# A change to a kernel

A Trainium2 kernel in raw Bass. Each change is traced through the code before it is run; then its result is given, and at the end why.

## The inputs

From the reference program:

~~~python
D_MODEL = 1024
BATCH = 1
SEQ = 256
DEPTH = 2
N_MIXERS = 3
BLOCK = 128
RMS_EPS = 1e-6
SWA_HEADS = 16
SWA_KV_HEADS = 2
SWA_HEAD_DIM = 64
SWA_WINDOW = 128
REL_BUCKETS = 32
REL_MAX_DIST = 128
SB_HEADS = 16
SB_HEAD_DIM = 64
MLA_HEADS = 16
MLA_NOPE_DIM = 64
MLA_ROPE_DIM = 32
MLA_V_DIM = 64
MLA_Q_RANK = 384
MLA_KV_RANK = 256
ROPE_THETA = 10000.0
FFN_DIM = 2816
N_EXPERTS = 8
TOP_K = 2
EXPERT_DIM = 3584
kernel_name = 'hybrid_swa_stickbreak_mla_moe_trunk'
_drawn_inputs = setup_inputs
def setup_inputs(seed: int = 0) -> dict:
    key = jax.random.key(seed)
    ks = jax.random.split(key, 24)
    f32 = jnp.float32
    nA, nB, nC = _n_layers_of(0), _n_layers_of(1), _n_layers_of(2)
    n_dense, n_moe = len(range(0, DEPTH, 2)), len(range(1, DEPTH, 2))
    def w(k, shape, fan_in):
        return jax.random.normal(k, shape, f32) * (fan_in ** -0.5)
    def gain(k, shape):
        return 1.0 + 0.02 * jax.random.normal(k, shape, f32)
    qkv_a = (SWA_HEADS + 2 * SWA_KV_HEADS) * SWA_HEAD_DIM
    mla_down = MLA_Q_RANK + MLA_KV_RANK + MLA_ROPE_DIM
    return {
        'x': jax.random.normal(ks[0], (BATCH, SEQ, D_MODEL), f32),
        'rel_bias': 0.5 * jax.random.normal(ks[1], (REL_BUCKETS, SWA_HEADS), f32),
        'attn_norm': gain(ks[2], (DEPTH, D_MODEL)),
        'ffn_norm': gain(ks[3], (DEPTH, D_MODEL)),
        'final_norm': gain(ks[4], (D_MODEL,)),
        'swa_w_qkv': w(ks[5], (nA, D_MODEL, qkv_a), D_MODEL),
        'swa_b_qkv': 0.02 * jax.random.normal(ks[6], (nA, qkv_a), f32),
        'swa_sinks': 0.5 * jax.random.normal(ks[7], (nA, SWA_HEADS), f32),
        'swa_w_o': w(ks[8], (nA, SWA_HEADS * SWA_HEAD_DIM, D_MODEL), SWA_HEADS * SWA_HEAD_DIM),
        'sb_w_qkv': w(ks[9], (nB, D_MODEL, 3 * SB_HEADS * SB_HEAD_DIM), D_MODEL),
        'sb_w_o': w(ks[10], (nB, SB_HEADS * SB_HEAD_DIM, D_MODEL), SB_HEADS * SB_HEAD_DIM),
        'mla_w_down': w(ks[11], (nC, D_MODEL, mla_down), D_MODEL),
        'mla_q_norm': gain(ks[12], (nC, MLA_Q_RANK)),
        'mla_w_uq': w(ks[13], (nC, MLA_Q_RANK, MLA_HEADS * (MLA_NOPE_DIM + MLA_ROPE_DIM)), MLA_Q_RANK),
        'mla_kv_norm': gain(ks[14], (nC, MLA_KV_RANK)),
        'mla_w_ukv': w(ks[15], (nC, MLA_KV_RANK, MLA_HEADS * (MLA_NOPE_DIM + MLA_V_DIM)), MLA_KV_RANK),
        'mla_w_o': w(ks[16], (nC, MLA_HEADS * MLA_V_DIM, D_MODEL), MLA_HEADS * MLA_V_DIM),
        'ffn_w_gate': w(ks[17], (n_dense, D_MODEL, FFN_DIM), D_MODEL),
        'ffn_w_up': w(ks[18], (n_dense, D_MODEL, FFN_DIM), D_MODEL),
        'ffn_w_down': w(ks[19], (n_dense, FFN_DIM, D_MODEL), FFN_DIM),
        'moe_router': w(ks[20], (n_moe, D_MODEL, N_EXPERTS), D_MODEL),
        'moe_w_gate': w(ks[21], (n_moe, N_EXPERTS, D_MODEL, EXPERT_DIM), D_MODEL),
        'moe_w_up': w(ks[22], (n_moe, N_EXPERTS, D_MODEL, EXPERT_DIM), D_MODEL),
        'moe_w_down': w(ks[23], (n_moe, N_EXPERTS, EXPERT_DIM, D_MODEL), EXPERT_DIM),
    }
def setup_inputs(seed=0):
    import zlib
    import numpy as np
    out = dict(_drawn_inputs(seed))
    spreads = {}
    factors = {'final_norm': 2.872, 'swa_sinks': 5.349}
    for name, (base, spread) in spreads.items():
        noise = np.random.default_rng([zlib.crc32(name.encode()), seed]).standard_normal(out[name].shape)
        drawn = base * np.exp(spread * noise) if base else spread * noise
        out[name] = __import__('jax').numpy.asarray(drawn.astype(out[name].dtype))
    for name, factor in factors.items():
        out[name] = (out[name] * factor).astype(out[name].dtype)
    return out
~~~

## The kernel

This version passes the check below. Parts that the changes do not touch are left out, as marked.

~~~python
from contextlib import ExitStack
import numpy as np
import concourse.bass as bass
from concourse import mybir
F32 = mybir.dt.float32
F32R = mybir.dt.float32r
I32 = mybir.dt.int32
U32 = mybir.dt.uint32
ALU = mybir.AluOpType
ACT = mybir.ActivationFunctionType
AX = mybir.AxisListType
P = 128
SEQ, D = 256, 1024
TB = SEQ // P
DT = D // P
HALF = 512
DH = D // HALF
H, HD = 16, 64
FT = H * HD // P
KV = 2
WINDOW = 128
GROUP = 4
# ... lines 23 to 25 left out
E, EDIM = 8, 3584
BT = HALF // P
QUAD = 32
GROUPS = P // QUAD
CHUNKS = 3
CAP = CHUNKS * QUAD
SPAN = EDIM // GROUPS
BLOCKS = EDIM // P
TURNS = BLOCKS // 2
PART = SPAN // 2
SPAN_TILES = SPAN // P
OUT = D // GROUPS
FILL_ORDER = (0, 1, 8, 9, 2, 3, 4, 5, 6, 7)
SLOTS = len(FILL_ORDER)
AREA_SLOTS = 4
SLOT = EDIM
LOADS = 2 * DT + 2 * GROUPS
LIGHT = (1, 3, 5, 7)
LIGHT_CHUNKS = 2
LIGHT_CAP = LIGHT_CHUNKS * QUAD
HEAVY_BEFORE = E - len(LIGHT)
RANKS = [LIGHT.index(n) + HEAVY_BEFORE if n in LIGHT else n - sum(m < n for m in LIGHT) for n in range(E)]
BEFORE_LOOP = E - 2
PASSES = 1 + -(-(SEQ - LIGHT_CAP) // LIGHT_CAP)
# ... lines 50 to 55 stand in the diff
    return i * light + HEAVY_BEFORE * (heavy - light)
QKV_TILES = (H + 2 * KV) * HD // P
OTHERS = QKV_TILES + 2 * DT
EPS = 1e-6
SCALE = HD ** -0.5
# ... lines 61 to 64 left out
NORM_ORDER = [(tb, dh) for dh in range(DH) for tb in range(TB)]
HALF_T = DT // 2
RAW = 7
SPLIT = 3
FFN_BLOCKS = -(-FFN_TILES // BT)
def block_order(blocks):
    order = []
# ... lines 72 to 76 left out
        kind, b = name[1:]
        return kind != "down" and b < FFN_BLOCKS - 1 and (kind, b) != ("gate", 0)
    return name in (("q1", 1), ("k1", 0), ("k1", 1))
def unit_ends():
    ends, at = [], {}
    def add(name, *keys):
        at[name] = len(ends)
# ... lines 84 to 87 left out
    for kind, b in block_order(FFN_BLOCKS):
# ... lines 89 to 107 left out
    kind = LOAD_ENDS[m]
# ... lines 109 to 111 left out
def parted(i):
    return not isinstance(i, int) or i >= E - 1
# ... lines 114 to 130 left out
C_IDENT, C_TRI, C_BEFORE, C_FLIP, C_IOTA = 0, P, 2 * P, 3 * P, 4 * P
# ... lines 132 to 147 left out
    for tb in range(TB):
# ... lines 149 to 164 left out
class Uses:
    def __init__(self):
        self.at, self.fills, self.frees, self.next = {}, [0] * 8, [0] * 8, 0
    def use(self, key, bank=None, counted=True):
        if bank is None:
            bank = self.next
            self.next = (bank + 1) % 8
        self.at[key] = (bank, self.fills[bank], self.frees[bank])
# ... lines 173 to 188 left out
        for half in range(2):
            u.use(("s1", g, half), banks[half])
        for half in range(2):
            u.use(("s0", g, half), banks[2 + half])
    def swa_transposes(g, banks):
        for t, bank in enumerate(banks):
# ... lines 195 to 205 left out
    for tb, bank in enumerate((4, 5)):
        u.use(("wo0", 0, tb), bank)
    u.use(("oT0", 1), 6)
    for tb, bank in enumerate((2, 7)):
# ... lines 210 to 215 left out
        for j, bank in enumerate(banks):
# ... lines 217 to 220 left out
        for kind in ("gate", "up"):
# ... lines 222 to 228 left out
    for tb in range(TB):
        for dh in range(DH):
# ... lines 231 to 234 left out
    for j, bank in ((2, 6), (3, 2)):
# ... lines 236 to 242 left out
        for half in range(2):
            u.use(("z", b, half), 2 * (b % 2) + half)
    for vh in range(2):
        for tb in range(TB):
# ... lines 247 to 249 left out
    for dh in range(DH):
        for tb in range(TB):
# ... lines 252 to 260 left out
    for kind in ("g", "u"):
# ... lines 262 to 265 left out
    for part in range(2):
# ... lines 267 to 274 left out
USES, FILLS, FREES = plan()
# ... lines 276 to 283 left out
    return (key if isinstance(key, str) else key[0]) in IN_LOOP
class Steps:
    def __init__(self, engine, sem):
        self.engine, self.sem, self.n, self.i, self.each = engine, sem, 0, None, 0
# ... lines 288 to 290 left out
    def settle(self):
        self.engine.wait_ge(self.sem, self.n if self.i is None else self.i * self.each + self.n)
# ... lines 293 to 300 left out
def build(nc, a):
    ctx = ExitStack()
    with ctx:
        def sb(name, shape, dt=F32):
            return ctx.enter_context(nc.sbuf_tensor(name, shape, dt))
# ... lines 306 to 313 left out
        work = free_later[:, TB * D + 4096:TB * D + 4096 + 4608]
# ... lines 315 to 321 left out
        columns = sb("columns", [P, OTHERS])
# ... lines 323 to 330 left out
        w0 = 2 * KV * HD
# ... lines 332 to 353 left out
        order_rank = sb("order_rank", [P, E])
        item_expert = sb("item_expert", [P, E], I32)
        pcol = sb("pcol", [P, TB, 1])
        top = sb("top", [P, TB, E])
# ... lines 358 to 366 stand in the diff
        with nc.sbuf_tensor("split_area", [P, split_size + input_size + 6 * HALF], F32R) as split_area:
            pass
        late_area = sb("late_area", [P, split_size + input_size + 6 * HALF])
        def place_of(area, n):
# ... lines 371 to 374 left out
        inT = split_area[:, split_size:split_size + input_size].rearrange("p (a t s) -> p a t s", a=2, t=DT)
# ... lines 376 to 379 left out
        slots = ([raw_area[:, n * SLOT:(n + 1) * SLOT] for n in range(AREA_SLOTS)]
                 + [late_area[:, n * pitch:n * pitch + SLOT] for n in range(AREA_SLOTS)]
                 + [free_later[:, n * SLOT:(n + 1) * SLOT] for n in range(2)])
        spare = [late_area[:, n * pitch + SLOT:(n + 1) * pitch] for n in range(AREA_SLOTS)]
# ... lines 384 to 389 left out
        before = consts[:, C_BEFORE:C_BEFORE + P]
        flip = consts[:, C_FLIP:C_FLIP + P]
        iota = consts[:, C_IOTA:C_IOTA + SEQ]
# ... lines 393 to 401 left out
        w0 = split_size + input_size
# ... lines 403 to 406 left out
        w0 = (2 * TB + 2) * E * E
# ... lines 408 to 418 left out
        w0 = 3 * P * GROUP
        score = [area.rearrange("p (a k) -> p a k", a=GROUP) for area in
                 (early_h[:, :, :].rearrange("p t d -> p (t d)")[:, 0:w0], work[:, 0:w0], work[:, w0:2 * w0])]
        probs = work[:, 2 * w0:3 * w0]
# ... lines 423 to 428 left out
        soft = [pair(work, 4 + n) for n in range(2)]
        stick = ([pair(early_h[:, :, :].rearrange("p t d -> p (t d)"), n) for n in range(2)] + [pair(work, n) for n in range(4)]
                 + soft)
        fail_high = [pair(hid, 2 * n) for n in range(2)]
        fail_low = [pair(hid, 2 * n + 1) for n in range(2)]
        f_silu = work[:, 0:2 * HALF]
        f_prod = work[:, 2 * HALF:4 * HALF]
        f_gate = work[:, 4 * HALF:6 * HALF]
# ... lines 437 to 451 stand in the diff
        last_rows_full = sem("last_rows_full")
        loads_used = sem("loads_used")
        scattered = sem("scattered")
        hidden_ready = sem("hidden_ready")
        x_added = sem("x_added")
        place_back_ready = sem("place_back_ready")
# ... lines 458 to 522 left out
        def begin(pe, key, i=None):
            b, _, n = USES[key]
            if looped(key):
                pe.wait_ge(psum_free[b], ahead_of(i, FREES[b], LIGHT_FREES[b]) + (n - none_back(b, i)))
            elif n > 0:
                pe.wait_ge(psum_free[b], n)
            return bank[:, b, :]
        def filled(ins, key):
            ins.then_inc(psum_full[USES[key][0]], 1)
        def full(eng, key, i=None):
            b, n, _ = USES[key]
            eng.wait_ge(psum_full[b], ahead_of(i, FILLS[b], LIGHT_FILLS[b]) + (n + 1 - none_back(b, i)) if looped(key) else n + 1)
            return bank[:, b, :]
        def freed(ins, key):
            ins.then_inc(psum_free[USES[key][0]], 1)
        def taken(eng, key, i=None):
            b, _, n = USES[key]
            eng.wait_ge(psum_free[b], ahead_of(i, FREES[b], LIGHT_FREES[b]) + (n + 1 - none_back(b, i)) if looped(key) else n + 1)
# ... lines 541 to 552 left out
        for kind in ("gate", "up"):
            for n in range(2):
                narrow[AT[("ffn", kind, FFN_BLOCKS - 1)] + n] = FFN - (FFN_BLOCKS - 1) * HALF
        def make_high(act, n):
# ... lines 557 to 561 left out
            nc.scalar.copy(high[n % SPLIT][:, :, 0:c], raw[r][:, :, 0:c]).then_inc(high_done, 1)
        def make_high_halves(act, n):
            r, c = n % RAW, narrow.get(n, HALF)
            act.wait_ge(raw_full[r], 16)
            for part, signal in ((0, half_high), (1, high_done)):
                tiles = slice(part * HALF_T // 2, (part + 1) * HALF_T // 2)
                nc.scalar.copy(high[n % SPLIT][:, tiles, 0:c], raw[r][:, tiles, 0:c]).then_inc(signal, 1)
        def make_low_halves(dve, n, halves):
            r, c = n % RAW, narrow.get(n, HALF)
            for part, made, signal in ((0, half_high, half_low), (1, high_done, low_done)):
                dve.wait_ge(made, halves if part == 0 else n + 1)
                tiles = slice(part * HALF_T // 2, (part + 1) * HALF_T // 2)
                nc.vector.tensor_tensor(low[n % SPLIT][:, tiles, 0:c], raw[r][:, tiles, 0:c],
                                        high[n % SPLIT][:, tiles, 0:c].bitcast(F32), ALU.subtract).then_inc(signal, 1)
# ... lines 576 to 580 left out
        def make_low_half(dve, n, part):
            dve.wait_ge(high_done, n + 1)
            tiles = slice(part * HALF_T // 2, (part + 1) * HALF_T // 2)
            ins = nc.vector.tensor_tensor(low[n % SPLIT][:, tiles, :], raw[n % RAW][:, tiles, :],
                                          high[n % SPLIT][:, tiles, :].bitcast(F32), ALU.subtract)
            if part == 1:
# ... lines 587 to 593 left out
        def by_rows(slot):
            return slot[:, :, :].rearrange("p (t c) n -> p t (c n)", c=DH)
        def probabilities(engine, g):
            s = score[g % 3]
            for tb, c0, c1 in ((1, 0, 2 * P), (0, 2 * P, 3 * P)):
                inv = inverse[:, g % 3, tb, :].unsqueeze(2).to_broadcast([P, GROUP, c1 - c0])
# ... lines 600 to 608 stand in the diff
        @block.sync
        def _(sp):
            for tb in range(TB):
                sp.dma_start(x[:, tb, :], a["x"][0, tb * P:(tb + 1) * P, :]).then_inc(x_loaded[tb], 16)
# ... lines 613 to 616 left out
            def row_half(n, w, k, c0, c1):
                r0 = k * HALF_T * P
                load(n, raw[n % RAW][:, :, 0:c1 - c0],
                     w[r0:r0 + HALF_T * P, c0:c1].rearrange("(t p) n -> p t n", p=P))
            def columns(n, w, c0, c1):
                for k in range(2):
                    row_half(n + k, w, k, c0, c1)
# ... lines 624 to 634 left out
            def rows(n, w, r0, r1):
# ... lines 636 to 671 left out
            def expert_loads(e, i):
                for m in range(LOADS):
# ... lines 674 to 685 left out
                    c0 = (m - 2 * DT) * SLOT
                    if m == LOADS - 1 and parted(i):
                        sp.dma_start(slot[:, 0:SLOT - D], w[:, c0:c0 + SLOT - D]).then_inc(arrived, 16)
                        sp.dma_start(slot[:, SLOT - D:SLOT], w[:, c0 + SLOT - D:c0 + SLOT]).then_inc(last_rows_full, 16)
                        continue
                    sp.dma_start(slot, w[:, c0:c0 + SLOT]).then_inc(arrived, 16)
# ... lines 692 to 703 left out
            for tb in range(TB):
                for dh in range(DH):
                    if (tb, dh) == (1, 1):
                        sp.wait_ge(half_scaled, 1)
                    else:
                        sp.wait_ge(h_ready, TB * GROUPS * (len(NORMS) - 1 - LATE) + DH * tb + dh + 1)
                    cols = slice(dh * HALF, (dh + 1) * HALF)
                    sp.dma_start(a["out"][0, tb * P:(tb + 1) * P, cols], h[:, tb, cols]).then_inc(stored, 16)
            sp.wait_ge(stored, 16 * TB * DH)
        @block.gpsimd
        def _(pool):
# ... lines 715 to 726 left out
            pool.dma_start(kv_bias[:, :], a["swa_b_qkv"][0:1, H * HD:].to_broadcast([P, 2 * KV * HD])).then_inc(kv_bias_loaded, 16)
# ... lines 728 to 743 left out
            nc.gpsimd.tensor_tensor(router[:, :, 0:E], router[:, :, 0:E],
                                    gains[3].unsqueeze(2).to_broadcast([P, DT, E]), ALU.mult).then_inc(router_ready, 1)
# ... lines 746 to 752 left out
        def _(act):
            def load_gain(k):
                name, layer = NORMS[k]
                row = a[name].rearrange("(o d) -> o d", o=1) if layer is None else a[name][layer:layer + 1]
                act.dma_start(gain_row[:, :], row.to_broadcast([P, D])).then_inc(gain_loaded, 16)
# ... lines 758 to 809 left out
            def input_part_high(name, j):
                b = full(act, (name, j))
                nc.scalar.copy(inT_high[:, 2 * j:2 * j + 2, :].rearrange("p t s -> p (t s)"), b).then_inc(input_high_ready, 1)
# ... lines 813 to 884 left out
            act.dma_start(final_gain[:, :], a["final_norm"].rearrange("(o d) -> o d", o=1).to_broadcast([P, D])).then_inc(
                final_gain_loaded, 16)
            def ffn_high(b):
                cols = 2 * HALF if b < FFN_BLOCKS - 1 else HALF
# ... lines 889 to 896 left out
                nc.scalar.copy(hidden(b)[0], f_prod[:, 0:cols]).then_inc(f_high_ready, 1)
            for kind, b in block_order(FFN_BLOCKS):
                if kind == "gate" and whole_depth(("ffn", kind, b)):
                    for c in range(2):
                        split_to(AT[("ffn", kind, b)] + c + SPLIT)
                        act.wait_ge(gate_scaled, 2 * (b - 1) + c + 1)
                        cols = slice(c * HALF, (c + 1) * HALF)
                        nc.scalar.activation(f_silu[:, cols], f_gate[:, cols], ACT.Silu).then_inc(silu_done, 1)
                    continue
                split_to(end(("ffn", kind, b)) + (1 if (kind, b) == ("down", FFN_BLOCKS - 1) else SPLIT - 1))
                if kind == "gate":
                    for c in range(2 if b < FFN_BLOCKS - 1 else 1):
                        taken(act, ("fg", b, c))
                        cols = slice(c * HALF, (c + 1) * HALF)
                        nc.scalar.activation(f_silu[:, cols], f_gate[:, cols], ACT.Silu).then_inc(silu_done, 1)
# ... lines 912 to 957 left out
            def routed_part(j):
                b = full(act, ("xT", j))
                freed(nc.scalar.copy(routed[:, 2 * j:2 * j + 2, :].rearrange("p t s -> p (t s)"), b), ("xT", j))
            norm(3, added("wo1"), lambda: (routed_part(1), routed_part(3)))
            nc.scalar.preload_act_table(ACT.Exp)
            act.wait_ge(gap_ready, 1)
# ... lines 964 to 982 stand in the diff
                item(n)
            act.wait_ge(items_ready, 1)
            items = act.value_load(n_items[0:1, 0:1], min_val=E, max_val=PASSES * E)
            with act.Fori(E - 1, items) as i:
# ... lines 987 to 989 left out
            for tb in range(TB):
                for dh in range(DH):
                    act.wait_ge(x_added, tb * DH + dh + 1)
# ... lines 993 to 996 left out
            nc.scalar.mul(h[:, 1, HALF:D], x_gained[1], rstd[:, k, 1:2]).then_inc(half_scaled, 1)
        @block.vector
        def _(dve):
# ... lines 1000 to 1006 left out
            def add_to_x(key, tb, dh, i=None, scale=None):
                b = full(dve, key, i)
                part = x[:, tb, dh * HALF:(dh + 1) * HALF]
# ... lines 1010 to 1018 left out
            def norm(k, name=None, unit=None):
                def sum_of_halves(tb, sums):
                    dve.wait_ge(sumsq_ready, sums)
                    V.tensor_tensor(total_sq[:, tb:tb + 1], sumsq[:, tb, 0:1], sumsq[:, tb, 1:2],
                                    ALU.add).then_inc(total_sq_ready, 1)
# ... lines 1024 to 1029 left out
                def scaled(tb, quarters=range(GROUPS)):
                    for q in quarters:
                        rows, gain = [v.rearrange("p (t q f) -> p q t f", q=GROUPS, f=QUAD)[:, q, :, :]
# ... lines 1033 to 1059 left out
            def input_part_low(name, j):
                inputs[0] += 1
                dve.wait_ge(input_high_ready, inputs[0])
                part = slice(2 * j, 2 * j + 2)
# ... lines 1064 to 1074 left out
            def row_scales(k, unit=None):
                dve.wait_ge(sumsq_ready, TB * DH * (k + 1))
                V.tensor_tensor(total_sq[:, :], sumsq[:, :, 0], sumsq[:, :, 1], ALU.add).then_inc(total_sq_ready, TB)
# ... lines 1078 to 1090 left out
            def late_norm(k, name, unit, early, scales=(None, None)):
                def add(dh, tb):
# ... lines 1093 to 1141 left out
            freed(V.tensor_copy(columns[:, :], b[:, 0:OTHERS]), "columns")
# ... lines 1143 to 1230 left out
            for kind, b in block_order(FFN_BLOCKS):
                if whole_depth(("ffn", kind, b)):
                    for c in range(2):
# ... lines 1234 to 1239 left out
                        else:
# ... lines 1241 to 1244 left out
                            V.tensor_tensor(f_prod[:, cols], f_silu[:, cols], f_up[:, cols], ALU.mult).then_inc(prod_ready, 1)
# ... lines 1246 to 1257 left out
                if kind == "up":
                    for c in range(2 if b < FFN_BLOCKS - 1 else 1):
# ... lines 1260 to 1263 left out
                        cols = slice(c * HALF, (c + 1) * HALF)
# ... lines 1265 to 1291 left out
            def clamp(b):
# ... lines 1293 to 1296 left out
                V.tensor_scalar(soft[b % 2], bank[:, lo:lo + 2, 0:3 * P], SOFT_TOP, None, ALU.min).then_inc(clamped_ready, 1)
            def soft_plus(b):
                lo = 2 * (b % 2)
                dve.wait_ge(soft_ready, b + 1)
                V.tensor_tensor(soft[b % 2], bank[:, lo:lo + 2, 0:3 * P], soft[b % 2], ALU.max).then_inc(fail_ready, 1)
# ... lines 1302 to 1372 left out
            V.tensor_tensor(R[6], R[1], R[4], ALU.add).then_inc(picks_ready, 1)
# ... lines 1374 to 1381 left out
            def at_pass(n):
                return slice(n % E, n % E + 1) if isinstance(n, int) else bass.ds(n & (E - 1), 1)
            def choose(e):
                steps.mark(V.tensor_copy(pcol[:, :, :], posm[:, :, e]))
                steps.settle()
                for tb in range(TB):
                    ins = V.tensor_scalar(place[:, tb, :], iota[:, 1:CAP + 1], pcol[:, tb, :], None, ALU.is_equal)
# ... lines 1389 to 1391 left out
            def choose_weights(e):
                weights_of(comb[:, :, e])
            def slots_spread():
                steps.settle()
# ... lines 1396 to 1417 stand in the diff
                here = posm[:, :, at_pass(i)]
                steps.mark(V.tensor_scalar(here, here, -float(chunks(i) * QUAD), None, ALU.add))
                choose(at_pass(i + 1))
                choose_weights(at_pass(i + 1))
                p = full(dve, "next", i)
# ... lines 1423 to 1443 stand in the diff
                                     order_key[:, :].unsqueeze(2).to_broadcast([P, E, E]), ALU.is_gt))
                link(V.tensor_reduce(order_rank[:, :], item_at[:, :, :], axis=AX.X, op=ALU.add))
                link(V.tensor_tensor(item_at[:, :, :], order_rank[:, :].unsqueeze(1).to_broadcast([P, E, E]),
                                     rank_row.unsqueeze(2).to_broadcast([P, E, E]), ALU.is_equal))
                rows = [P, 2 * TB + 2, E, E]
                link(V.tensor_tensor(item_parts[:, :, :, :], by_expert[:, :, :].unsqueeze(2).to_broadcast(rows),
                                     item_at[:, :, :].unsqueeze(1).to_broadcast(rows), ALU.mult))
                link(V.tensor_reduce(by_item[:, :, :], item_parts[:, :, :, :], axis=AX.X, op=ALU.add))
# ... lines 1452 to 1457 left out
                link(V.tensor_reduce(crowd[:, PASSES + 1:PASSES + 2], crowd[:, 1:PASSES + 1], axis=AX.X, op=ALU.add))
                V.tensor_copy(n_items[:, 0:1], crowd[:, PASSES + 1:PASSES + 2])
                V.tensor_scalar(n_items[:, 1:2], crowd[:, PASSES + 1:PASSES + 2], -float(BEFORE_LOOP), None,
                                ALU.add).then_inc(items_ready, 1)
# ... lines 1462 to 1470 left out
            link(V.tensor_tensor(first_comb, R[7], R[8], ALU.add))
            weights_of(first_comb[:, :, 0:1])
            b = full(dve, ("first gather", 1))
            freed(V.tensor_copy(gathered[1], b[:, 0:4 * CAP].rearrange("p (t s) -> p t s", t=4)), ("first gather", 1))
            b = full(dve, "first slots")
            freed(V.tensor_copy(next_slots[0:CAP, :], b[0:CAP, 0:3]), "first slots")
            taken(dve, "first slots")
# ... lines 1478 to 1481 left out
            dve.wait_ge(items_ready, 1)
            items = dve.value_load(n_items[0:1, 0:1], min_val=E, max_val=PASSES * E)
            with dve.Fori(E - 1, items) as i:
                steps.loop(i, E - 1, 7)
# ... lines 1486 to 1492 stand in the diff
                V.tensor_tensor(total_sq[:, tb:tb + 1], sumsq[:, tb, 0:1], sumsq[:, tb, 1:2],
                                ALU.add).then_inc(total_sq_ready, 1)
            def root_inverse(tb):
                dve.wait_ge(root_ready, TB * k + tb + 1)
                V.reciprocal(rstd[:, k, tb:tb + 1], root[:, tb:tb + 1]).then_inc(rstd_ready, 1)
            def half_scaled_here(tb, dh):
                cols = slice(dh * HALF, (dh + 1) * HALF)
                V.scalar_tensor_tensor(h[:, tb, cols], x[:, tb, cols], rstd[:, k, tb:tb + 1], final_gain[:, cols],
# ... lines 1501 to 1510 left out
            dve.wait_ge(x_added, TB * DH)
# ... lines 1512 to 1515 left out
            V.tensor_tensor(x_gained[1], x[:, 1, HALF:D], final_gain[:, HALF:D], ALU.mult).then_inc(half_gained, 1)
# ... lines 1517 to 1520 left out
        def _(pe):
            def mm(out, lhsT, rhs, start, stop, **kw):
                return nc.tensor.matmul(out, lhsT, rhs, start=start, stop=stop, **kw)
# ... lines 1524 to 1573 left out
            def tokens(tb):
                return slice(tb * P, (tb + 1) * P)
# ... lines 1576 to 1593 left out
            def by_features(keys, n0, between=None, middle=None):
                for k in range(2):
                    w = unit(n0 + k)
                    for j, key in enumerate(keys):
                        b = begin(pe, key) if k == 0 else bank[:, USES[key][0], :]
                        for s in range(2):
                            for t in range(HALF_T):
                                cols = slice((2 * j + s) * P, (2 * j + s + 1) * P)
# ... lines 1602 to 1611 left out
            def by_features_deep(keys, n0, middle=None, between=None):
                for c in range(2):
                    w = unit(n0 + c)
                    wh, wl = by_tiles(w[0]), by_tiles(w[1])
                    for s in range(2):
# ... lines 1617 to 1619 left out
                        for t in range(DT):
                            inputs(t, every)
                            cols = slice(s * P, (s + 1) * P)
# ... lines 1623 to 1647 left out
                filled(nc.tensor.transpose(b[:, 0:OTHERS], other_rows, ident[0:OTHERS, 0:OTHERS]), "columns")
# ... lines 1649 to 1813 left out
            def sb_scores(n):
# ... lines 1815 to 1823 left out
                for half in range(2):
                    diagonal = z[half].rearrange("p (k s) -> p k s", k=TB)[:, :, 0:P]
                    ins = mm(diagonal, mask_scale[:, :], mask_tri[:, :].unsqueeze(1).to_broadcast([P, TB, P]), False, False,
                             skip_group_check=True)
# ... lines 1828 to 1844 left out
            def sb_sums(n):
                pe.wait_ge(fail_high_ready, n + 1)
                pe.wait_ge(fail_low_ready, n + 1)
                for half in range(2):
                    b = bank[:, USES[("z", n, half)][0], :]
                    parts = (fail_high[n % 2][:, half, :], fail_low[n % 2][:, half, :])
# ... lines 1851 to 1912 left out
            for t in range(DT):
# ... lines 1914 to 1916 left out
                ins = mm(b[j * QUAD:(j + 1) * QUAD, 0:SEQ], router[:, t, :], routed[:, t, :], t < 4, t >= 4,
                         skip_group_check=True)
# ... lines 1919 to 1921 left out
            for tb in range(TB):
                ins = mm(b[:, tb * E:(tb + 1) * E], quad_logits[:, tokens(tb)], fold, tb == 0, tb == TB - 1,
                         skip_group_check=True)
# ... lines 1925 to 1932 left out
            def quad(j):
                return slice(j * QUAD, (j + 1) * QUAD)
            def gather(name, cap, i=None):
                outs = [begin(pe, (name, part), i) for part in range(2)]
                for tb in range(TB):
                    if i is None:
                        pe.wait_ge(h_ready, GROUPS * (tb + 1))
                    for part in range(2):
                        for n in range(HALF_T):
                            for q in range(GROUPS):
                                c0 = q * OUT + (part * HALF_T + n) * QUAD
# ... lines 1944 to 1947 left out
            def slot_sums(key, i=None):
                b = begin(pe, key, i)
                for tb in range(TB):
                    for c in range(CHUNKS):
                        ins = mm(b[quad(c), 0:3], place[:, tb, quad(c)], token[:, tb, :], tb == 0, tb == TB - 1,
                                 skip_group_check=True)
# ... lines 1954 to 1958 left out
            def load_done(ins, m):
                if m not in LOAD_ENDS:
                    ins.then_inc(loads_used, 1)
            def gate_or_up(kind, m0, i, k):
                def part(b, t, w):
                    key = (kind, b)
                    out = begin(pe, key, i) if t == 0 else bank[:, USES[key][0], :]
                    w = w.rearrange("p (j f r) -> p j f r", j=GROUPS, f=QUAD)
                    for j in range(GROUPS):
                        ins = mm(out[quad(j), 0:PART].rearrange("p (f r) -> p f r", f=QUAD), gathered[t // HALF_T][:, t % HALF_T, quad(b // 2)],
                                 w[:, j, :, b % 2 * TURNS:(b % 2 + 1) * TURNS], t == 0, t == DT - 1,
                                 skip_group_check=True)
# ... lines 1971 to 2029 stand in the diff
                    if j == 1 and begun:
                        results_back(i)
            def item(i, first=False, k=None):
                if first:
                    taken(pe, ("first gather", 0))
                else:
                    for part in range(2):
                        taken(pe, ("gather", part), i - 1)
                gate_or_up("g", 0, i, k)
                pe.wait_ge(place_ready, i + 2)
                pe.wait_ge(weights_ready, i + 2)
                slot_sums("next", i)
                gate_or_up("u", DT, i, k)
# ... lines 2043 to 2059 stand in the diff
            gather("first gather", CAP)
            pe.wait_ge(weights_ready, 1)
            slot_sums("first slots")
            for n in range(E - 1):
# ... lines 2064 to 2085 left out
~~~

## The check

Each version is built for the chip and then run in the instruction-level simulator with its race detector on. The run must end, and the outputs must be finite and agree with the reference within bounds. A version can fail by a data race, a semaphore race, a deadlock, NaN or inf, wrong values, a read of memory that it has not written, or a refusal by the build. The simulator fills memory that was never written with NaN and refuses most reads of bytes that still belong to an earlier tile.

## Change 1, to the kernel above

~~~diff
--- before.py
+++ after.py
@@ -50,6 +50,8 @@
 assert LIGHT[-1] == E - 1
 def chunks(i):
     return CHUNKS if isinstance(i, int) and i % E not in LIGHT else LIGHT_CHUNKS
+def parts_order(i):
+    return [b for half in range(2) for b in range(half, 2 * chunks(i), 2)]
 def ahead_of(i, heavy, light):
     if isinstance(i, int):
         return sum(light if e in LIGHT else heavy for e in range(i))
@@ -358,9 +360,9 @@
         top_at = sb("top_at", [P, TB, E], U32)
         token = sb("token", [P, TB, 3])
         next_slots = sb("next_slots", [P, 3])
-        next_sum = sb("next_sum", [P, CHUNKS, 3])
-        slot_sum = sb("slot_sum", [P, CHUNKS, 3])
-        slot_token = sb("slot_token", [P, CHUNKS])
+        next_sum = sb("next_sum", [P, CHUNKS + 1, 3])
+        slot_sum = sb("slot_sum", [P, CHUNKS + 1, 3])
+        slot_token = sb("slot_token", [P, CHUNKS + 1])
         n_items = sb("n_items", [P, 2], I32)
         split_size = 2 * SPLIT * unit_size
         input_size = 2 * DT * SEQ
@@ -437,15 +439,16 @@
         f_up = work[:, 6 * HALF:8 * HALF]
         head_sums = [work[:, n * HALF:(n + 1) * HALF] for n in range(2)]
         w0 = 2 * SLOT - TB * D - 4096
-        act_up = work[:, w0:w0 + CHUNKS * SPAN].rearrange("p (c f) -> p c f", c=CHUNKS)
+        act_up = work[:, w0:w0 + CHUNKS * SPAN]
         w0 += CHUNKS * SPAN
-        y_sb = work[:, w0:w0 + CHUNKS * OUT].rearrange("p (c n) -> p c n", c=CHUNKS)
-        place_back = [spare[c // 2][:, c % 2 * SEQ:(c % 2 + 1) * SEQ] for c in range(CHUNKS)]
+        y_joint = work[:, w0:w0 + HALF]
+        y_third = spare[0][:, 0:HALF]
+        back_joint, back_third = spare[1][:, 0:SEQ], work[:, w0 + HALF:w0 + HALF + SEQ]
         place = spare[1][:, SEQ:SEQ + TB * CAP].rearrange("p (t s) -> p t s", t=TB)
         gathered = [spare[2 + part][:, 0:HALF_T * CAP].rearrange("p (t s) -> p t s", t=HALF_T) for part in range(2)]
         x_gained = [kv_area[:, n * HALF:(n + 1) * HALF] for n in range(TB)]
         w0 = split_size + input_size
-        hidden_turned = late_area[:, w0:w0 + CHUNKS * SPAN].rearrange("p (c f) -> p c f", c=CHUNKS)
+        hidden_turned = late_area[:, w0:w0 + CHUNKS * SPAN]
         bank = ctx.enter_context(nc.psum_tensor("bank", [P, 8, HALF], F32))
         bias_dram = nc.dram_tensor("bias_dram", [H, 2 * WINDOW], F32)
         load_full = [sem(f"load_full{n}") for n in range(SLOTS)]
@@ -600,9 +603,15 @@
                 ins = engine.tensor_tensor(s[:, :, c0:c1], s[:, :, c0:c1], inv, ALU.mult)
             ins.then_inc(probs_ready[g], 1)
         def swiglu_part(b):
-            return act_up[:, b // 2, b % 2 * PART:(b % 2 + 1) * PART]
-        def by_rows_of_down(v):
-            return v.rearrange("p (r f) -> p r f", f=QUAD)
+            if b < 2 * LIGHT_CHUNKS:
+                joint = act_up[:, b % 2 * SPAN:(b % 2 + 1) * SPAN]
+                return joint.rearrange("p (r c f) -> p r c f", c=LIGHT_CHUNKS, f=QUAD)[:, :, b // 2, :]
+            third = act_up[:, LIGHT_CHUNKS * SPAN + b % 2 * PART:LIGHT_CHUNKS * SPAN + (b % 2 + 1) * PART]
+            return third.rearrange("p (r f) -> p r f", f=QUAD)
+        def turned_by(b):
+            if b < 2 * LIGHT_CHUNKS:
+                return slice(b % 2 * SPAN, (b % 2 + 1) * SPAN)
+            return slice(LIGHT_CHUNKS * SPAN + b % 2 * PART, LIGHT_CHUNKS * SPAN + (b % 2 + 1) * PART)
         def from_bank(p):
             return p[:, 0:PART].rearrange("p (f r) -> p r f", f=QUAD)
         block = ctx.enter_context(nc.Block())
@@ -964,19 +973,19 @@
             nc.scalar.activation(picks[:, 5, :], picks[:, 4, :], ACT.Exp).then_inc(gap_exp, 1)
             nc.scalar.preload_act_table(ACT.Silu)
             def item(i):
-                for b in range(2 * chunks(i)):
+                for b in parts_order(i):
                     p = full(act, ("g", b), i)
-                    freed(nc.scalar.activation(by_rows_of_down(swiglu_part(b)), from_bank(p), ACT.Silu), ("g", b))
+                    freed(nc.scalar.activation(swiglu_part(b), from_bank(p), ACT.Silu), ("g", b))
                 cap = chunks(i + 1) * QUAD
                 for part in range(2):
                     p = full(act, ("gather", part), i)
                     freed(nc.scalar.copy(gathered[part][:, :, 0:cap], p[:, 0:HALF_T * cap].rearrange("p (t s) -> p t s", t=HALF_T)),
                           ("gather", part))
                 p = full(act, ("y", 0), i)
-                freed(nc.scalar.copy(y_sb[:, 0:2, :], p.rearrange("p (c n) -> p c n", c=2)), ("y", 0))
+                freed(nc.scalar.copy(y_joint, p), ("y", 0))
                 if chunks(i) == CHUNKS:
                     p = full(act, ("y", 1), i)
-                    freed(nc.scalar.copy(y_sb[:, 2, :], p[:, 0:OUT]), ("y", 1))
+                    freed(nc.scalar.copy(y_third, p), ("y", 1))
             b = full(act, ("first gather", 0))
             freed(nc.scalar.copy(gathered[0], b[:, 0:4 * CAP].rearrange("p (t s) -> p t s", t=4)), ("first gather", 0))
             for n in range(E - 1):
@@ -1396,22 +1405,26 @@
                 for j in range(GROUPS):
                     for c in range(CHUNKS):
                         ins = V.tensor_copy(next_sum[j * QUAD:(j + 1) * QUAD, c, :], next_slots[c * QUAD:(c + 1) * QUAD, :])
+                for a in range(2):
+                    ins = V.tensor_copy(next_sum[a * HD:(a + 1) * HD, CHUNKS, :], next_slots[0:HD, :])
                 link(ins)
-            def rows_placed(parts):
+            def rows_placed(third):
                 link(V.tensor_scalar(slot_token[:, :], slot_sum[:, :, 2], -float(SEQ), float(SEQ), ALU.mult, ALU.add))
                 link(V.tensor_tensor(slot_token[:, :], slot_token[:, :], slot_sum[:, :, 0], ALU.add))
-                for c in parts:
-                    ins = V.tensor_scalar(place_back[c], iota, slot_token[:, c:c + 1], None, ALU.is_equal)
-                ins.then_inc(place_back_ready, 1)
+                if third:
+                    V.tensor_scalar(back_third, iota, slot_token[:, CHUNKS - 1:CHUNKS], None, ALU.is_equal)
+                V.tensor_scalar(back_joint, iota, slot_token[:, CHUNKS:CHUNKS + 1], None,
+                                ALU.is_equal).then_inc(place_back_ready, 1)
             def results_added(i):
-                for q in range(GROUPS):
-                    p = full(dve, ("back", q), i).rearrange("p (t n) -> p t n", t=TB)
-                    part = x[:, :, q * OUT:(q + 1) * OUT]
-                    freed(V.tensor_tensor(part, part, p, ALU.add), ("back", q))
+                for tb in range(TB):
+                    for dh in range(DH):
+                        p = full(dve, ("back", tb * DH + dh), i)
+                        part = x[:, tb, dh * HALF:(dh + 1) * HALF]
+                        freed(V.tensor_tensor(part, part, p, ALU.add), ("back", tb * DH + dh))
             def item(i, first=False):
                 if not first:
                     full(dve, ("gather", 1), i - 1)
-                    rows_placed(range(chunks(i - 1) if isinstance(i, int) else CHUNKS))
+                    rows_placed(not isinstance(i, int) or chunks(i - 1) == CHUNKS)
                 link(V.tensor_copy(slot_sum[:, :, :], next_sum[:, :, :]))
                 if chunks(i) < CHUNKS:
                     link(V.memset(slot_sum[:, chunks(i):CHUNKS, 2:3], 0.0))
@@ -1423,21 +1436,23 @@
                 freed(V.tensor_copy(next_slots[0:CAP, :], p[0:CAP, 0:3]), "next")
                 taken(dve, "next", i)
                 slots_spread()
-                for b in range(2 * chunks(i)):
+                for b in parts_order(i):
                     p = full(dve, ("u", b), i)
                     taken(dve, ("g", b), i)
                     weight = slot_sum[:, b // 2, 1:2]
-                    hidden_part = by_rows_of_down(swiglu_part(b))
+                    hidden_part = swiglu_part(b)
                     freed(V.scalar_tensor_tensor(hidden_part, from_bank(p), weight, hidden_part, ALU.mult, ALU.mult), ("u", b))
+                    if b < LIGHT_CHUNKS:
+                        continue
+                    if b < 2 * LIGHT_CHUNKS:
+                        taken(dve, ("u", b - LIGHT_CHUNKS), i)
                     taken(dve, ("u", b), i)
-                    V.transpose(hidden_turned[:, b // 2, b % 2 * PART:(b % 2 + 1) * PART],
-                                swiglu_part(b)).then_inc(hidden_ready, 1)
+                    V.transpose(hidden_turned[:, turned_by(b)], act_up[:, turned_by(b)]).then_inc(hidden_ready, 1)
                 if not first:
                     results_added(i)
             def row_added(tb, dh):
-                first = tb * GROUPS + 2 * dh
-                part = x[:, tb, dh * HALF:(dh + 1) * HALF].rearrange("p (q n) -> p q n", q=2)
-                V.tensor_tensor(part, part, bank[:, first:first + 2, 0:OUT], ALU.add).then_inc(x_added, 1)
+                part = x[:, tb, dh * HALF:(dh + 1) * HALF]
+                V.tensor_tensor(part, part, bank[:, tb * DH + dh, :], ALU.add).then_inc(x_added, 1)
             def items_ordered():
                 link(V.scalar_tensor_tensor(order_key[:, :], by_expert[:, 2 * TB, :], float(E), tie, ALU.mult, ALU.subtract))
                 link(V.tensor_tensor(item_at[:, :, :], order_key[:, :].unsqueeze(1).to_broadcast([P, E, E]),
@@ -1486,7 +1501,7 @@
                 item(i)
                 steps.end()
             steps.after(items - 1)
-            rows_placed(range(LIGHT_CHUNKS))
+            rows_placed(False)
             k = len(NORMS) - 1
             def sums_added(tb):
                 dve.wait_ge(sumsq_ready, len(NORM_ORDER) * k + DH * (tb + 1))
@@ -1971,59 +1986,66 @@
                     if t == DT - 1:
                         filled(ins, key)
                     return ins
-                joint, parts = DT if kind == "g" else DT - 2, 2 * chunks(i)
+                joint, parts = DT if kind == "g" else DT - 2, parts_order(i)
                 for t in range(joint):
                     w = load(m0 + t, i, k)
-                    for b in range(parts):
+                    for b in parts:
                         ins = part(b, t, w)
                     load_done(ins, m0 + t)
                 last = [(t, load(m0 + t, i, k)) for t in range(joint, DT)]
-                for b in range(parts):
+                for b in parts:
                     for t, w in last:
                         ins = part(b, t, w)
-                        if b == parts - 1:
+                        if b == parts[-1]:
                             load_done(ins, m0 + t)
             def results_back(i):
                 pe.wait_ge(place_back_ready, i)
                 taken(pe, ("y", 0), i - 1)
                 if not isinstance(i, int) or chunks(i - 1) == CHUNKS:
                     taken(pe, ("y", 1), i - 1 if isinstance(i, int) else E - 2)
-                parts = chunks(i - 1) if isinstance(i, int) else CHUNKS
-                outs = [begin(pe, ("back", q), i) for q in range(GROUPS)]
-                for tb in range(TB):
-                    for c in range(parts):
-                        for q in range(GROUPS):
-                            ins = mm(outs[q][:, tb * OUT:(tb + 1) * OUT], place_back[c][quad(q), tokens(tb)],
-                                     y_sb[quad(q), c, :], (tb, c) == (0, 0), c == parts - 1, skip_group_check=True)
-                            if (tb, c) == (TB - 1, parts - 1):
-                                filled(ins, ("back", q))
+                parts = [(back_joint, y_joint)]
+                if not isinstance(i, int) or chunks(i - 1) == CHUNKS:
+                    parts.append((back_third, y_third))
+                outs = [begin(pe, ("back", n), i) for n in range(TB * DH)]
+                for n, (back, y) in enumerate(parts):
+                    for tb in range(TB):
+                        for dh in range(DH):
+                            rows = slice(dh * HD, (dh + 1) * HD)
+                            ins = mm(outs[tb * DH + dh], back[rows, tokens(tb)], y[rows, :], n == 0, n == len(parts) - 1,
+                                     skip_group_check=True)
+                            if n == len(parts) - 1:
+                                filled(ins, ("back", tb * DH + dh))
             def expert_down(i, begun, k):
+                third = chunks(i) == CHUNKS
+                ready = ahead_of(i, 4, 2)
+                y = begin(pe, ("y", 0), i)
+                y_three = begin(pe, ("y", 1), i) if third else None
                 for j in range(GROUPS):
                     m = 2 * DT + 2 * j
                     w = [load(m, i, k), None]
-                    order = [(s, c) for s in range(SPAN_TILES) for c in range(chunks(i))]
-                    if j == GROUPS - 1 and not parted(i):
-                        order.sort(key=lambda sc: (min(sc[0], SPAN_TILES // 2 + 1), sc[1] * (sc[0] > SPAN_TILES // 2)))
-                    for s, c in order:
-                        if s == SPAN_TILES // 2 and w[1] is None:
+                    for tiles in (range(SPAN_TILES // 2), range(SPAN_TILES // 2, SPAN_TILES)):
+                        if tiles[0] > 0:
                             w[1] = load(m + 1, i, k)
-                        n = j * SPAN_TILES + s
-                        if n == BLOCKS - 1 and c == 0 and parted(i):
-                            pe.wait_ge(last_rows_full, k * 16)
-                        if n % (BLOCKS // 2) == 0:
-                            pe.wait_ge(hidden_ready, ahead_of(i, 2 * CHUNKS, 2 * LIGHT_CHUNKS) + (2 * c + n // (BLOCKS // 2) + 1))
-                        first, final = (j, s) == (0, 0), (j, s) == (GROUPS - 1, SPAN_TILES - 1)
-                        key = ("y", c // 2)
-                        out = begin(pe, key, i) if first and c != 1 else bank[:, USES[key][0], :]
-                        cols = slice(c % 2 * OUT, (c % 2 + 1) * OUT)
-                        for q in range(GROUPS):
-                            part, c0 = divmod(s * D + q * OUT, SLOT)
-                            ins = mm(out[quad(q), cols], hidden_turned[:, c, n * QUAD:(n + 1) * QUAD], w[part][:, c0:c0 + OUT],
-                                     first and c != 1, final, skip_group_check=True)
-                        if final and c > 0:
-                            filled(ins, key)
-                        if s == SPAN_TILES // 2 and c == chunks(i) - 1:
-                            load_done(ins, m)
+                        for joint in (True, False) if third else (True,):
+                            for s in tiles:
+                                n = j * SPAN_TILES + s
+                                if n == BLOCKS - 1 and parted(i):
+                                    pe.wait_ge(last_rows_full, k * 16)
+                                if n % TURNS == 0:
+                                    pe.wait_ge(hidden_ready, ready + n // TURNS * (2 if third else 1) + (1 if joint else 2))
+                                for dh in range(DH):
+                                    part, c0 = divmod(s * D + dh * HALF, SLOT)
+                                    if joint:
+                                        ins = mm(y[dh * HD:(dh + 1) * HD, :], hidden_turned[:, n * HD:(n + 1) * HD],
+                                                 w[part][:, c0:c0 + HALF], n == 0, n == BLOCKS - 1, skip_group_check=True)
+                                    else:
+                                        c1 = LIGHT_CHUNKS * SPAN + n * QUAD
+                                        ins = mm(y_three[quad(2 * dh + n % 2), :], hidden_turned[:, c1:c1 + QUAD],
+                                                 w[part][:, c0:c0 + HALF], n < 2, n >= BLOCKS - 2, skip_group_check=True)
+                                    if s == SPAN_TILES // 2 and dh == 0 and joint != third:
+                                        load_done(ins, m)
+                            if n == BLOCKS - 1:
+                                filled(ins, ("y", 0 if joint else 1))
                     load_done(ins, m + 1)
                     if j == 0:
                         gather("gather", chunks(i + 1) * QUAD, i)
@@ -2043,17 +2065,14 @@
                 expert_down(i, not first, k)
             def last_scattered(i):
                 pe.wait_ge(place_back_ready, i + 1)
-                for b in range(2 * CHUNKS):
-                    taken(pe, ("u", b), i if b < 2 * LIGHT_CHUNKS else E - 2)
-                for q in range(GROUPS):
-                    taken(pe, ("back", q), i)
+                for n in range(TB * DH):
+                    taken(pe, ("back", n), i)
                 taken(pe, ("y", 0), i)
-                taken(pe, "next", i)
                 for tb in range(TB):
-                    for c in range(LIGHT_CHUNKS):
-                        for q in range(GROUPS):
-                            ins = mm(bank[:, tb * GROUPS + q, 0:OUT], place_back[c][quad(q), tokens(tb)],
-                                     y_sb[quad(q), c, :], c == 0, c == LIGHT_CHUNKS - 1, skip_group_check=True)
+                    for dh in range(DH):
+                        rows = slice(dh * HD, (dh + 1) * HD)
+                        ins = mm(bank[:, tb * DH + dh, :], back_joint[rows, tokens(tb)], y_joint[rows, :], True, True,
+                                 skip_group_check=True)
                     ins.then_inc(scattered, 1)
             keep_clock(("first gather", 1), 1)
             pe.wait_ge(place_ready, 1)
~~~

### Trace

1. The hunks in order.
- `parts_order`: the order of the g/u parts.
- `next_sum`, `slot_sum`, `slot_token` gain a column, index 3.
- `act_up` and `hidden_turned` become flat. `y_sb` becomes `y_joint` (work) and `y_third` (`spare[0]`). `place_back` becomes `back_joint` (`spare[1]`) and `back_third` (work).
- `swiglu_part` changes and `turned_by` is new.
- ACT `item`: part order and y copies.
- DVE: `slots_spread`, `rows_placed`, `results_added`, fewer `hidden_ready` increments, `row_added` on banks 0..3, and the tail call.
- PE: part order, `results_back`, `expert_down`, and `last_scattered` with fewer waits.

2. Constants: SPAN 896, PART 448, TURNS 14, BLOCKS 28, SPAN_TILES 7, OUT 256, HD 64. `parts_order` gives 0,2,4,1,3,5 for a heavy item and 0,2,1,3 for a light one. The last element is still `2*chunks-1`, so `parts[-1]` names the part that was last before. Do two parts of one kind share a bank, so that the new order breaks the USES numbers? All parts of a kind accumulate together over t, so their banks differ. ACT frees g parts in the new order, but needs only fills that PE issued before any u part. No cycle.

3. Layout. The gate bank has quad j, column f*28+r of span j. `from_bank` gives [P,14,32]. The joint target is half*896 + r*64 + c*32 + f, also [P,14,32]. `V.transpose` over 896 columns turns 28 blocks of 32x32, as the old one turned 14. Afterwards partition j*32+f, column n*64 + c*32 + slot holds hidden row p*28+n, with n = half*14+r. `hidden_turned[:, n * HD:(n + 1) * HD]` is then 64 slots for block n. The third chunk starts at 1792, at 1792 + n*32. Its end is 2688 = CHUNKS*SPAN. Layout closes.

4. Are all writers of a joint half finished before its transpose? For b=2, `taken(dve, ("u", b - LIGHT_CHUNKS), i)` waits for u0's free and the next line for u2's; b=3 does u1 and u3. Each STT waits for its g part's free. ACT and DVE may work on interleaved 32-column runs of one half, but the bytes are disjoint. Closed.

5. `hidden_ready`. Heavy: increments at b=2, 4, 3, 5, giving joint 0, third 0, joint 1, third 1. PE waits ready+1, +2 at n=0 and +3, +4 at n=14. Light: increments at b=2, 3; waits +1, +2. Items 0..6 sum to 4*4+3*2 = 22, and `ahead_of(7, 4, 2)` symbolically is 14+4*2 = 22. Exact. PE waits for the last transpose of an item before the next item's g fills, so ACT cannot overwrite `act_up` early. DVE rewrites `hidden_turned` only after u fills, which follow the previous down matmuls; the Trainium skill (TensorE page) states that matmuls complete in program order.

6. Down weights. c0 = s*1024 + dh*512, and SLOT = 7*512, so no piece crosses a slot. s=3, dh=0 is the last of part 0, at 3072; s=3, dh=1 is part 1 at 0. `load_done(ins, m)` fires at s=3, dh=0, in the third pass if there is one, else in the joint pass: once, after the last use. `last_rows_full` guards n=27, whose columns are 2560..3583 of part 1, the delayed D columns. Parted items are light, so no third pass misses that wait.

7. PSUM flags. Joint output: 64 partitions per dh, start at n=0, stop at 27, each dh clearing its own two quadrants. Third: `quad(2 * dh + n % 2)`, start at n=0 for the even quads and n=1 for the odd ones, stop at 26 and 27. Per the Trainium skill's PSUM page, clearing is per bank and quadrant, so no group clears another's bits. All 128 partitions of both banks are written before ACT copies them. `filled` fires once for y0 and once for y1, on the n=27 matmul of each pass.

8. Do the earlier `begin` calls for y0 and y1 hang? DVE frees u parts as they fill and waits for "back" only after them; ACT needs only g, gather and y fills. Neither needs a matmul that comes after the begin to free the y banks' earlier use. Closed.

9. Slot columns. Column 3 gets `next_slots[0:HD, :]` on both 64-partition halves, so row dh*64 + c*32 + slot matches `y_joint`. Column 2 repeats chunk 2 in all quads, so the 64-row contraction adds the even and odd partial sums of `y_three`. The 12 old and 2 new copies end in one `link(ins)`, so the loop's 7 steps are unchanged. `slot_token` reads four columns, all written through `next_sum`.

10. Stale third in the loop. At i=7 the previous item 6 is heavy and `y_third` is its result. At i=8 the light memset put 0 in column 2's last field, so slot_token = 256 + token, never met by iota 0..255; `back_third` is zero and `y_third` finite. Item 2 follows light item 1: `rows_placed(False)` and a single joint part in `results_back`. Consistent.

11. Ordering of `back_*` and y. DVE rewrites them only after `results_added` waited for all four "back" fills of the previous item, placed on the last part's matmuls. `place_back_ready` is on the joint write, behind the third's on the same queue. PE takes y0, and y1 when heavy. ACT's y copies come after y fills, behind `results_back` in PE order. Row tiles: partition half dh writes only banks with that dh, so different row tiles never share a bank.

12. Memory. Work: 1024+2688 = 3712, `y_joint` to 4224, `back_third` to 4480, the same end as old `y_sb`. `spare[0][:, 0:HALF]` covers the same 512 columns as two old `place_back` tiles; `back_joint` ends where `place` begins. `y_third` is first written by ACT at item 0. Other aliases of that strip lie in left-out lines, so no conflict can be shown.

13. `last_scattered` drops waits for u and "next". Are they implied? The last "back" frees come from DVE after its u and next reads in the same item; DVE's g waits cover ACT's g reads, and y0's free follows ACT's gather copies. DVE and ACT are strict FIFO. Banks 0..3 are thus quiet. `scattered` rises once per tb; tb 0 uses banks 0,1 and tb 1 banks 2,3, matching `row_added`, so no read meets a write on one bank. K=64 operands start at partitions 0 and 64, legal row tiles; M=64 outputs start at 0 and 64.

14. No fault is found. The riskiest access is the joint transpose over two u parts, closed by `taken(dve, ("u", b - LIGHT_CHUNKS), i)`; next come the dropped waits, closed by the four `taken(pe, ("back", n), i)`. Left-out aliases of `spare[0]` and the banks in `plan` keep some doubt. The forecast is a pass.

Verdict before the run: it passes the check (chance of passing: 84 in 100).

### Result

The version passed the check. It also gave the right result on a Trainium2 chip.

## Why change 1 passed

A near version failed with a data race:

~~~text
PsumBankConflict: PSUM bank conflict (core 0): PE WRITE(bank) and the earlier PE WRITE(bank) both use PSUM bank 0, partitions 0-31, and nothing orders them: the earlier instruction is PE instruction #3240 and engine PE is only synchronized with PE instructions through #3221. PSUM collision: two Tensor Engine matmuls from different row tiles (stationary operands at SBUF partitions 0 and 32, tiling mode 32x128) write the same PSUM bank quadrant (partitions 0-127 and 0-127) without ordering. The PE array runs different row tiles of one tiling mode concurrently; on trn2 this is NRT error 1004 (PSUM_COLLISION) at 4 or more fp32 columns per matmul and silently wrong sums at 1-2 columns.
[cut]
~~~

From that version to this one:

~~~diff
--- before.py
+++ after.py
@@ -443,6 +443,6 @@
         w0 += CHUNKS * SPAN
         y_joint = work[:, w0:w0 + HALF]
-        y_third = work[:, w0 + HALF:w0 + HALF + OUT]
-        back_joint, back_third = spare[0][:, 0:SEQ], spare[0][:, SEQ:2 * SEQ]
+        y_third = spare[0][:, 0:HALF]
+        back_joint, back_third = spare[1][:, 0:SEQ], work[:, w0 + HALF:w0 + HALF + SEQ]
         place = spare[1][:, SEQ:SEQ + TB * CAP].rearrange("p (t s) -> p t s", t=TB)
         gathered = [spare[2 + part][:, 0:HALF_T * CAP].rearrange("p (t s) -> p t s", t=HALF_T) for part in range(2)]
@@ -986,5 +986,5 @@
                 if chunks(i) == CHUNKS:
                     p = full(act, ("y", 1), i)
-                    freed(nc.scalar.copy(y_third, p[:, 0:OUT]), ("y", 1))
+                    freed(nc.scalar.copy(y_third, p), ("y", 1))
             b = full(act, ("first gather", 0))
             freed(nc.scalar.copy(gathered[0], b[:, 0:4 * CAP].rearrange("p (t s) -> p t s", t=4)), ("first gather", 0))
@@ -2004,20 +2004,16 @@
                 if not isinstance(i, int) or chunks(i - 1) == CHUNKS:
                     taken(pe, ("y", 1), i - 1 if isinstance(i, int) else E - 2)
-                third = not isinstance(i, int) or chunks(i - 1) == CHUNKS
+                parts = [(back_joint, y_joint)]
+                if not isinstance(i, int) or chunks(i - 1) == CHUNKS:
+                    parts.append((back_third, y_third))
                 outs = [begin(pe, ("back", n), i) for n in range(TB * DH)]
-                for tb in range(TB):
-                    for dh in range(DH):
-                        rows = slice(dh * HD, (dh + 1) * HD)
-                        ins = mm(outs[tb * DH + dh], back_joint[rows, tokens(tb)], y_joint[rows, :], True, not third,
-                                 skip_group_check=True)
-                        if not third:
-                            filled(ins, ("back", tb * DH + dh))
-                for tb in range(TB if third else 0):
-                    for q in range(GROUPS):
-                        n, c0 = tb * DH + q // 2, q % 2 * OUT
-                        ins = mm(outs[n][:, c0:c0 + OUT], back_third[quad(q), tokens(tb)], y_third[quad(q), :], False,
-                                 q % 2 == 1, skip_group_check=True)
-                        if q % 2 == 1:
-                            filled(ins, ("back", n))
+                for n, (back, y) in enumerate(parts):
+                    for tb in range(TB):
+                        for dh in range(DH):
+                            rows = slice(dh * HD, (dh + 1) * HD)
+                            ins = mm(outs[tb * DH + dh], back[rows, tokens(tb)], y[rows, :], n == 0, n == len(parts) - 1,
+                                     skip_group_check=True)
+                            if n == len(parts) - 1:
+                                filled(ins, ("back", tb * DH + dh))
             def expert_down(i, begun, k):
                 third = chunks(i) == CHUNKS
@@ -2028,31 +2024,27 @@
                     m = 2 * DT + 2 * j
                     w = [load(m, i, k), None]
-                    order = [(s, joint) for s in range(SPAN_TILES) for joint in ((True, False) if third else (True,))]
-                    if j == GROUPS - 1 and not parted(i):
-                        order.sort(key=lambda sc: (min(sc[0], SPAN_TILES // 2 + 1), (not sc[1]) * (sc[0] > SPAN_TILES // 2)))
-                    for s, joint in order:
-                        if s == SPAN_TILES // 2 and w[1] is None:
+                    for tiles in (range(SPAN_TILES // 2), range(SPAN_TILES // 2, SPAN_TILES)):
+                        if tiles[0] > 0:
                             w[1] = load(m + 1, i, k)
-                        n = j * SPAN_TILES + s
-                        if n == BLOCKS - 1 and parted(i):
-                            pe.wait_ge(last_rows_full, k * 16)
-                        if n % TURNS == 0:
-                            pe.wait_ge(hidden_ready, ready + n // TURNS * (2 if third else 1) + (1 if joint else 2))
-                        first, final = (j, s) == (0, 0), (j, s) == (GROUPS - 1, SPAN_TILES - 1)
-                        if joint:
-                            for dh in range(DH):
-                                part, c0 = divmod(s * D + dh * HALF, SLOT)
-                                ins = mm(y[dh * HD:(dh + 1) * HD, :], hidden_turned[:, n * HD:(n + 1) * HD],
-                                         w[part][:, c0:c0 + HALF], first, final, skip_group_check=True)
-                        else:
-                            for q in range(GROUPS):
-                                part, c0 = divmod(s * D + q * OUT, SLOT)
-                                c1 = LIGHT_CHUNKS * SPAN + n * QUAD
-                                ins = mm(y_three[quad(q), 0:OUT], hidden_turned[:, c1:c1 + QUAD],
-                                         w[part][:, c0:c0 + OUT], first, final, skip_group_check=True)
-                        if final:
-                            filled(ins, ("y", 0 if joint else 1))
-                        if s == SPAN_TILES // 2 and joint != third:
-                            load_done(ins, m)
+                        for joint in (True, False) if third else (True,):
+                            for s in tiles:
+                                n = j * SPAN_TILES + s
+                                if n == BLOCKS - 1 and parted(i):
+                                    pe.wait_ge(last_rows_full, k * 16)
+                                if n % TURNS == 0:
+                                    pe.wait_ge(hidden_ready, ready + n // TURNS * (2 if third else 1) + (1 if joint else 2))
+                                for dh in range(DH):
+                                    part, c0 = divmod(s * D + dh * HALF, SLOT)
+                                    if joint:
+                                        ins = mm(y[dh * HD:(dh + 1) * HD, :], hidden_turned[:, n * HD:(n + 1) * HD],
+                                                 w[part][:, c0:c0 + HALF], n == 0, n == BLOCKS - 1, skip_group_check=True)
+                                    else:
+                                        c1 = LIGHT_CHUNKS * SPAN + n * QUAD
+                                        ins = mm(y_three[quad(2 * dh + n % 2), :], hidden_turned[:, c1:c1 + QUAD],
+                                                 w[part][:, c0:c0 + HALF], n < 2, n >= BLOCKS - 2, skip_group_check=True)
+                                    if s == SPAN_TILES // 2 and dh == 0 and joint != third:
+                                        load_done(ins, m)
+                            if n == BLOCKS - 1:
+                                filled(ins, ("y", 0 if joint else 1))
                     load_done(ins, m + 1)
                     if j == 0:
~~~

The place that could most easily break is the scatter of the third chunk in `results_back`, which shares PSUM banks with the joint scatter. The joint matmul contracts 64 rows, `rows = slice(dh * HD, (dh + 1) * HD)`, into bank `tb * DH + dh`. In this version the third part goes through the same line, `mm(outs[tb * DH + dh], back[rows, tokens(tb)], y[rows, :], ...)`. Each output bank therefore takes only one row tile: rows 0-63 for dh 0, rows 64-127 for dh 1.

The near version contracted the third chunk by 32-row quads: `mm(outs[n][:, c0:c0 + OUT], back_third[quad(q), tokens(tb)], y_third[quad(q), :], ...)` with `n = tb * DH + q // 2`. Quads 0 and 1 start at partitions 0 and 32 and both write all partitions of one bank. The message names exactly those start partitions and tiling mode 32x128, so the pair is likely q = 0 and q = 1. Disjoint columns do not help: the rule, in the message and on the PSUM page, is that different row tiles of one tiling mode may not write one bank quadrant unordered.

The wider contraction needs `y_three[quad(2 * dh + n % 2), :]`, which puts even and odd block sums in the two quads of a half, and `slot_token` column 2 repeated in every quad.

The trace in hindsight. The forecast was right. Step 11 decided it: "different row tiles never share a bank". The near version's quads broke that, although each partition half still wrote only banks with its own dh: the two 32-row tiles of one half shared a bank. Steps 7 and 9 justify the 64-row contraction: even and odd partial sums in two quads, with the third chunk's tokens in every quad. Step 12 rested on left-out aliases of `spare[0]`, and step 14 on the bank numbers in `plan`; the pass settles both for the simulator run, and the chip run gave the right result. Step 11's row tile argument covers `results_back` and `last_scattered`; the down matmuls contract all 128 rows, so they have one row tile.

To carry over. When matmuls that contract fewer than 128 rows are regrouped, list for each PSUM bank quadrant the start partitions and tiling modes of the matmuls that write it; two different row tiles of one tiling mode need an ordering or separate banks or quadrants, even at disjoint columns.
